# A change to a kernel

A Trainium2 kernel in raw Bass. Each change is traced through the code before it is run; then its result is given, and at the end why.

## The inputs

From the reference program:

~~~python
D_MODEL = 1024
BATCH = 1
SEQ = 256
DEPTH = 2
CHUNK = 64
N_META = 16
N_PAD = CHUNK - N_META
N_MIXERS = 2
RMS_EPS = 1e-6
L2_EPS = 1e-6
GDN_QK_HEADS = 8
GDN_V_HEADS = 16
GDN_HEAD_DIM = 128
GDN_CONV = 4
GDN_KEY_DIM = GDN_QK_HEADS * GDN_HEAD_DIM
GDN_VAL_DIM = GDN_V_HEADS * GDN_HEAD_DIM
GDN_QKV_DIM = 2 * GDN_KEY_DIM + GDN_VAL_DIM
GDN_IN = GDN_QKV_DIM + GDN_VAL_DIM + 2 * GDN_V_HEADS
ML_HEADS = 4
ML_QK_DIM = 128
ML_V_DIM = 256
ML_GATE_CAP = 15.0
ML_QK_TOT = ML_HEADS * ML_QK_DIM
ML_V_TOT = ML_HEADS * ML_V_DIM
ML_IN = 2 * ML_QK_TOT + 2 * ML_V_TOT + 2 * ML_HEADS
FFN_DIM = 2816
FFN_CONV = 3
N_GDN_LAYERS = (DEPTH + 1) // 2
N_ML_LAYERS = DEPTH // 2
MEM_LEN = 256
POOL_GROUPS = 4
POOL_WINDOWS = (2, 4, 8, 16)
POOL_WIDTH = D_MODEL // 2
POOL_GC = POOL_WIDTH // POOL_GROUPS
N_HEADS = 8
HEAD_DIM = 64
ATTN_WIDTH = N_HEADS * HEAD_DIM
IDX_HEADS = 8
IDX_DIM = 64
TOPK_MAX = 256
Q_BLOCK = 128
ATTN_SCALE = HEAD_DIM ** -0.5
MEM_HEADS = 4
MEM_HEAD_DIM = 128
def setup_inputs(seed=0):
    out = dict(first_inputs(seed))
    for name, value in second_inputs(seed + 1).items():
        if name != "x":
            out[name + "_2"] = value
    return out
def setup_inputs(seed=0):
    import zlib
    import numpy as np
    out = dict(_drawn_inputs(seed))
    spreads = {}
    factors = {'ffn_conv_b': 3.852,
     'norm_g_2': 7.088,
     'pool_scale_2': 8.0,
     'mem_norm_g_2': 8.0,
     'rel_bias_2': 2.898}
    for name, (base, spread) in spreads.items():
        noise = np.random.default_rng([zlib.crc32(name.encode()), seed]).standard_normal(out[name].shape)
        drawn = base * np.exp(spread * noise) if base else spread * noise
        out[name] = __import__('jax').numpy.asarray(drawn.astype(out[name].dtype))
    for name, factor in factors.items():
        out[name] = (out[name] * factor).astype(out[name].dtype)
    return out
~~~

## The kernel

This version passes the check below. Parts that the changes do not touch are left out, as marked.

~~~python
from contextlib import ExitStack
import numpy as np
import concourse.bass as bass
from concourse import mybir
F32 = mybir.dt.float32
F32R = mybir.dt.float32r
ALU = mybir.AluOpType
ACT = mybir.ActivationFunctionType
AX = mybir.AxisListType.X
D = 1024
KD = 8
T = 272
# ... lines 13 to 86 left out
    def inc(self, *events, by=1):
        name = SEM.get(events[0][0], events[0][0])
        self.count[name] = self.count.get(name, 0) + by
        for e in events:
            self.value[e] = (name, self.count[name])
        return (events if self.dry else self.sem(name)), by
# ... lines 93 to 95 left out
    def wait_ge(self, *event):
        if self.dry:
            self.eng.due.append(event)
            return
        name, v = self.events.value[event]
        if self.seen.get(name, 0) < v:
            self.seen[name] = v
            self.eng.wait_ge(self.events.sem(name), v)
class Clock:
    def __init__(self, fixed, each, when):
        self.at, self.done, self.fixed, self.each, self.when = 0.0, 0.0, fixed, each, when
# ... lines 107 to 113 left out
    def then_inc(self, events, by):
        self.open[-1][3].extend(events)
# ... lines 116 to 159 left out
    def take(self, n):
        if self.col == UNIT:
            self.u += 1
            self.col = 0
            self.ahead(self.u + AHEAD - 1)
        u, c = self.u, self.col
        if c >= UNIT // 4:
            self.ahead(u + AHEAD, int(c >= 3 * UNIT // 4))
        assert c + n <= UNIT
        self.col += n
        return u, c
# ... lines 171 to 174 left out
    def get(self, *key):
        if self.gate.dry:
            i = self.idle.pop(0)
            self.table[key] = i, self.free.get(i, [])
        i, free = self.table[key]
        for e in free:
            self.gate.wait_ge(*e)
        return i
    def put(self, i, *events):
        self.free[i] = list(events)
        self.idle.append(i)
# ... lines 186 to 249 left out
def build(nc, arr):
    plan = []
    with ExitStack() as ctx:
        ev = Events(ctx, nc)
        inc = ev.inc
# ... lines 255 to 261 left out
        hsT = sb("hsT", [128, KD, T])
# ... lines 263 to 272 left out
        ARENA = 25152
        base = nc.sbuf_base
        arena = sb("arena", [128, ARENA])
        arenaR = nc.alloc_sbuf_tensor_at("arenaR", [128, ARENA], F32R, offset=base)
        rx = sb("rx", [128, 4])
        psum = [ctx.enter_context(nc.psum_tensor(f"ps{i}", [128, 512], F32)) for i in range(8)]
# ... lines 279 to 281 left out
        top = [0]
        def al(*shape, r=False, at=None):
            n = 1
            for s in shape:
                n *= s
            o = top[0] if at is None else at
            v = (arenaR if r else arena)[:, o:o + n]
            if at is None:
                top[0] += n
            assert o + n <= ARENA, o + n
            if len(shape) == 2:
                v = v.rearrange("p (a b) -> p a b", a=shape[0])
            elif len(shape) == 3:
                v = v.rearrange("p (a b c) -> p a b c", a=shape[0], b=shape[1])
            return v
# ... lines 297 to 309 left out
        def four(ap, a=4):
            return ap.rearrange("p (a b) -> p a b", a=a)
# ... lines 312 to 333 left out
        top[0] = 0
        oT = al(16, T)
# ... lines 336 to 339 left out
        mark = top[0]
# ... lines 341 to 343 left out
        top[0] = mark
        ktoks = [[al(256) for _ in range(3)] for _ in range(2)]
        kT2s = [al(2, T) for _ in range(2)]
        late = [oT[:, h:h + 4, :].rearrange("p a b -> p (a b)") for h in (8, 12)]
        ktoks.append([late[0][:, 0:256], late[1][:, 544:800], late[1][:, 800:1056]])
        kT2s.append(oT[:, 12:14, :])
        vtok = al(3, 512)
        rqks = [al(3, 4) for _ in range(4)]
        sqf = sq[:, :, :].rearrange("p a b -> p (a b)")
# ... lines 353 to 369 stand in the diff
            yield from ((m, k) for m in range(3 if cuts else 0, KD) for k in range(K))
        PAIRS = (0, 2, 4, 6, 8)
        def GS(c, n, P, h=0, m=16):
            return gs[0:P, c, n * 16 + h:n * 16 + h + m]
        top[0] = 0
        fH, fL, ct = al(NF, T, r=True), al(NF, T, r=True), [al(T) for _ in range(6)]
        ftop = top[0]
        rrep = al(8, 511)
        relb = al(8)
        hot = al(512)
        hotR, relH, relL = al(512, r=True), al(8, r=True), al(8, r=True)
        top[0] = ftop
        mtop = top[0]
        memx = al(2, D)
# ... lines 384 to 387 left out
        YB = ARENA - 16 * N
        assert top[0] <= YB
        mHs, mLs = [al(KD, N, r=True, at=YB)], [al(KD, N, r=True, at=YB + KD * N)]
        top[0] = 0
# ... lines 392 to 413 left out
        top[0] = 0
# ... lines 415 to 444 left out
        mHs.append(al(KD, N, r=True, at=m2))
        mLs.append(al(KD, N, r=True, at=m1))
        xg = al(KD, N, at=m0)
# ... lines 448 to 452 left out
        def skew(at, W_):
            a = scr[0:8, 0:128, 0:W_]
            return bass.AP(a.tensor, at, [[510, 128], [128 * 511, 8], [1, W_]])
        flow, bank = [], {}
        def ps(*key):
            return psum[bank[key][0]]
        GDN_TILES = []
# ... lines 460 to 466 stand in the diff
        def splits(q):
            u, h = q // 2, q % 2
            raw = ring[:, u % NSLOT, h * HALF:(h + 1) * HALF]
            x = slice(h * HALF, (h + 1) * HALF)
            return u, raw, splitH[:, u % NSPLIT, x], splitL[:, u % NSPLIT, x]
        def tensor(pe, run, dry):
# ... lines 473 to 476 left out
            fg = Banks(w, bank, (1, 2))
# ... lines 478 to 485 left out
            def until(*name):
                while dry and name not in done:
                    yield WAIT
            def take(n, key):
                u, c = feed.take(n)
                if dry:
                    plan.append((u, c, n, key))
                if c % HALF == 0:
                    q = 2 * u + c // HALF
                    w.wait_ge(low_on(q), q)
                x = u % NSPLIT
                return splitH[:, x, c:c + n], splitL[:, x, c:c + n], u if feed.col == UNIT else None
            def signal(ins, end, *events):
                e = list(events) + ([("unit", end)] if end is not None else [])
                if e:
                    ins.then_inc(*inc(*e))
# ... lines 502 to 506 left out
            def mm3(out, h, l, x, start, stop):
                mm(out, h, x[0], start, False)
                mm(out, h, x[1], False, False)
                return mm(out, l, x[0], False, stop)
            def both(h, l, n=T):
                return lambda k: (h[:, k, 0:n], l[:, k, 0:n])
            def norm_ready(i, k, part="lo"):
                w.wait_ge("nhi" if part == "hi" else "nlop" if k // 2 % 2 and i in ("xn0", "x0") else "nlo", i, k // 2)
            def dense(name, key, cols, K, rhs, n, need, freed, m0=0):
                for m, c0 in enumerate(cols, m0):
                    b = fg.get(name, m)
                    out = psum[b][:, 0:n]
                    for k in range(K):
                        h, l, end = take(128, (*key, k * 128, c0, 128))
# ... lines 521 to 529 left out
            def narrow(name, key, c0, n, banks, i, W_, freed):
                b = banks.get(name)
                out = psum[b][:, 0:W_]
                if feed.col != UNIT:
                    for k in range(KD):
                        h, l, end = take(128, (*key, "pad", k * 128, c0, n))
# ... lines 536 to 550 left out
            def tokens(name, key, c0, h, lo, need, freed):
                bs = [fg.get(name, x) for x in range(2)]
                for k in range(KD):
                    wh, wl, end = take(512, (*key, k * 128, c0, 512))
# ... lines 555 to 597 left out
            def borrow(n):
                if dry:
                    for _ in range(n):
                        i = bg.idle.pop(0)
                        fg.put(i, *bg.free.get(i, []))
            def repay():
                if dry:
                    for i in [i for i in fg.idle if i > 2]:
                        fg.idle.remove(i)
                        bg.put(i, *fg.free[i])
# ... lines 608 to 617 left out
            def mix_sums(name, key, K, rhs, n, need, first=0):
                d = dense(name, key, [128 * m for m in range(first, KD)], K, rhs, n, need, lambda m: [("nsc", name, m)], m0=first)
                for m in range(first, KD):
                    for k in range(K):
                        next(d)
                        if m == 7 and k == 3:
                            for e in st0["free"]:
                                w.wait_ge(*e)
                            b = bg.get("nS3", name)
                            outs = (psum[0][:, 0:4], *products(name))
                            frame(psum[0][:, 0:4], True)
                            frame(ps("nS3", name)[:, 0:8], True)
                            for q, src in enumerate((sq, sc, sb2)):
                                w.wait_ge("npq", name, q, 5)
                                tally(outs[q], src[:, 0], n)
                            for q, (src, e) in enumerate(((sq, "nsq"), (sc, "nsc"), (sb2, "nsb"))):
                                w.wait_ge(e, name, 6)
                                tally(outs[q], src[:, 6], n)
                        yield
                for _ in d:
                    pass
# ... lines 639 to 671 left out
            def lead(outs, rhs, n, need):
                bs = [fg.get(*name) for name, key, freed in outs]
# ... lines 674 to 682 left out
                for j in range(4):
                    for x, (name, key, freed) in enumerate(outs):
                        for k in (2 * j, 2 * j + 1):
                            h, l, end = take(128, key(k))
# ... lines 687 to 728 left out
            def vtr(g):
# ... lines 730 to 741 left out
            def core(g):
                Q, K = qkT[g % 3][:, 0:2, :], qkT[g % 3][:, 2:4, :]
# ... lines 744 to 869 left out
            def inv(g, c):
                o, P = TT[c]
                w_, Tt = W[c], W[c]["Tt"][g % 2]
# ... lines 873 to 911 left out
            def tri(g, c):
                R, Lt, Tt = TR[c][g % 2], W[c]["Lt"][g % 2], W[c]["Tt"][g % 2]
# ... lines 914 to 969 left out
                w.wait_ge("M", g, c, 64)
# ... lines 971 to 976 left out
            def out(g, c):
# ... lines 978 to 982 left out
                w.wait_ge("At", g, c)
                for h in range(4):
                    t = mm(psum[b][0:P, h * 128:(h + 1) * 128], w_["At"][g % 2][0:P, h, :], B["vn"][0:P, h, :])
                t.then_inc(*inc(("av", g, c)))
# ... lines 987 to 1004 left out
            def gdn():
# ... lines 1006 to 1011 left out
                for ph, tiles in enumerate(GDN_TILES):
# ... lines 1013 to 1028 left out
                    for m, (kind, x) in enumerate(tiles):
                        for k in range(KD):
                            next(d)
                            if k == KD - 1:
                                yield "go"
                                yield from flush()
                                if kind == 2 and ph >= 2:
                                    yield from until("vtr", ph - 2, 2)
                                if kind == 3:
                                    if x == 0:
                                        yield from until("vuse", 1, 2)
                                    if x == 4:
                                        yield from until("vtr", 2, 2)
                                    if x % 4 == 3:
                                        late.append(x // 4)
# ... lines 1044 to 1046 left out
                    yield from flush()
                    yield "go"
                    if ph == 0:
# ... lines 1050 to 1058 stand in the diff
                borrow(2)
                up = ("ffn_w_up", layer)
                yield from lead([((name + "u", m), lambda k, m=m: (*up, k * 128, FFN_COLS[m], 128), [("fc", name, m, 2)])
                                 for m in range(3)], both(aH, aL, n), n, need)
                d = dense(name + "u", up, FFN_COLS[3:], KD, both(aH, aL, n), n, need, lambda m: [("fc", name, m, 2)], m0=3)
                for _ in d:
                    yield
                repay()
                give_back()
                def need2(k, part="lo"):
                    w.wait_ge("fLp", name, k)
                yield from (mix_sums if name == "f0" else mix_out)(
                    name, ("ffn_w_down", layer), NF, both(fH[:, :, drop:n], fL[:, :, drop:n], n - drop), n - drop, need2)
# ... lines 1072 to 1090 left out
            def mls():
# ... lines 1092 to 1112 left out
                for h in range(4):
                    yield from room(bg, 2)
                    bs = [bg.get("mqk", h, 0), bg.get("mqk", h, 1)]
# ... lines 1116 to 1160 left out
            def mlstm():
# ... lines 1162 to 1166 left out
                part = lambda name, c0, m0, m1, rhs, n, freed: dense(name, ("ml_w_in", 0), [c0 + 128 * m for m in range(m0, m1)], KD,
# ... lines 1168 to 1186 left out
                bs = [fg.get("ml", m) for m in range(3)]
                for m, k in in_turn(KD, PAIRS):
# ... lines 1189 to 1191 left out
                    h, l, end = take(128, ("ml_w_out", 0, k * 128, 128 * m, 128))
# ... lines 1193 to 1333 left out
            def second(l):
# ... lines 1335 to 1358 left out
                for k in range(KD):
                    h, lo, end = take(128, ("w_in_2", l, "dup", k * 128, 3584, 64))
# ... lines 1361 to 1382 left out
                for g in range(4):
                    h, lo, end = take(128, ("pool_w_2", l, g, 0, 0, 128))
# ... lines 1385 to 1446 left out
            def main():
                w.wait_ge("ld")
                for k in range(KD):
# ... lines 1450 to 1455 left out
                    if k == 4:
                        b = bg.get("nRb", "in")
                        w.wait_ge("irr")
                        for c, (o, P) in enumerate(TT):
                            t = mm(psum[b][:, o:o + P], dum[0:P, 4 + c:5 + c].broadcast_to([P, 128]), ident[0:P, 0:P])
                        t.then_inc(*inc(("nRb", "in")))
# ... lines 1462 to 1470 stand in the diff
                yield from until("rel")
                add_norm("f0", "mln", T)
                yield from mlstm()
# ... lines 1474 to 1476 left out
                yield from until("mem")
# ... lines 1478 to 1487 left out
        def scalar(act, run, dry):
            w = Gate(act, ev, dry)
            dums, squared = [0], []
            def split(q):
# ... lines 1492 to 1495 left out
                act.activation(hi, raw, ACT.Copy, bias=0.0, scale=1.0).then_inc(*inc(("hi", q)))
            feed = Feed(split)
            def a(out, in_, f, bias=0.0, scale=1.0, accum=None):
                return act.activation(out, in_, f, bias=bias, scale=scale, accum_out=accum)
# ... lines 1500 to 1509 left out
            def scale(i, k, hs, g, n):
                w.wait_ge("php" if k >= 6 else "ph", i, k // 2)
                a(mixT[:, k, 0:n], hs[:, k, :], ACT.Copy, scale=V("norm_w" if i != "xn0" else "ng2", g + k)).then_inc(*inc(("sca", i, k)))
            def highs(i, n, x=mixT):
                for j in range(4):
                    s = slice(2 * j, 2 * j + 2)
                    w.wait_ge("nm", i, j)
                    a(aH[:, s, 0:n], x[:, s, 0:n], ACT.Copy).then_inc(*inc(("nhi", i, j)))
# ... lines 1518 to 1523 left out
            def biases(h):
                w.wait_ge("rel", h)
                a(rrep[:, h, :], ps("rel", h)[:, 0:511], ACT.Copy).then_inc(*inc(("rrep", h)))
            def add_norm(mix, i, n):
# ... lines 1528 to 1531 left out
                if mix == "gdn":
# ... lines 1533 to 1539 left out
                    yield
            def mix_sums(name, K, n, gi, cuts=()):
                if not cuts:
# ... lines 1543 to 1548 stand in the diff
                        b = ps(name, m)[:, 0:n]
                        w.wait_ge("tile", name, m)
                        a(sq[:, m, 0:n], b, ACT.Square).then_inc(*inc(("nsq", name, m)))
                        a(mixT[:, m, 0:n], b, ACT.Copy, scale=V("norm_w", gi + m)).then_inc(*inc(("nmx", name, m)))
                        a(sc[:, m, 0:n], b, ACT.Square, scale=V("norm_w", gi + m)).then_inc(*inc(("nsc", name, m)))
                    yield
            def mix_out(name, K, n, gi):
                dummy()
                for m in range(KD):
                    for k in range(K):
                        feed.take(128)
                        if k == K - 1:
                            w.wait_ge("tile", name, m)
                            a(mixT[:, m, 0:n], ps(name, m)[:, 0:n], ACT.Copy, scale=V("norm_w", gi + m))
# ... lines 1563 to 1587 left out
            def vtr(g):
                for c, (o, P) in enumerate(TT):
                    if g:
                        w.wait_ge(*(("rr", g - 1, c) if c else ("tr", g - 1, 0)))
                    w.wait_ge("vtr", g, c)
                    a(vtok[0:P, c, :], ps("vtr", g, c)[0:P, :], ACT.Copy).then_inc(*inc(("vtok", g, c)))
                    yield
            def core(g):
                rqk = rqks[g]
                w.wait_ge("qk", g)
                if g:
                    w.wait_ge("At", g - 1, 0)
# ... lines 1600 to 1609 left out
                for j in range(2):
                    w.wait_ge("kT2p", g, j)
                    a(kT2s[g % 3][:, j, :], ps("kT2", g, j)[:, 0:T], ACT.Copy).then_inc(*inc(("kT2", g, j)))
                    yield
                for part in PARTS:
                    for c in part:
                        yield
                    for c in part:
                        P = TT[c][1]
                        w.wait_ge("E", g, c)
                        a(W[c]["E"][0:P], W[c]["E"][0:P], ACT.Exp).then_inc(*inc(("Ee", g, c)))
# ... lines 1621 to 1634 left out
                    a(W[c]["E"][0:P], four(ps("cm", g, c, s)[0:P, 0:4 * P]), ACT.Copy).then_inc(*inc(("M", g, c, s)))
# ... lines 1636 to 1639 left out
            def tri(g, c):
                R, Lt, Tt = TR[c][g % 2], W[c]["Lt"][g % 2], W[c]["Tt"][g % 2]
                w.wait_ge("Lt", g, c)
# ... lines 1643 to 1646 left out
                for s in LV[1:]:
                    w.wait_ge("cm", g, c, s)
                    a(R["M"], four(ps("cm", g, c, s)[:, 0:128]), ACT.Copy).then_inc(*inc(("M", g, c, s)))
# ... lines 1650 to 1653 left out
                    t = a(quad(R["M"], q), four(quad(ps("cm", g, c, 32), q)[:, 0:128]), ACT.Copy)
                t.then_inc(*inc(("M", g, c, 32)))
# ... lines 1656 to 1658 left out
                a(R["T64"][64:128], four(ps("cm", g, c, 64)[64:128, 0:256]), ACT.Copy).then_inc(*inc(("M", g, c, 64)))
                yield
                yield
            def out(g, c):
# ... lines 1663 to 1677 left out
                if g < 3:
                    w.wait_ge("otr", g, c)
                    a(oT[:, 4 * g:4 * g + 4, o:o + P], four(ps("otr", g, c)[:, 0:4 * P]), ACT.Copy,
                      scale=V("gnw", 0)).then_inc(*inc(("oT", g, c)))
            def gdn():
                yield
                for ph, tiles in enumerate(GDN_TILES):
# ... lines 1685 to 1697 left out
                    for m, (kind, x) in enumerate(tiles):
                        for k in range(KD):
                            feed.take(128)
                            if k == KD - 1:
                                yield
                                flush()
                                if kind < 3:
                                    if ph == 3 and m < 4:
                                        w.wait_ge("qs", 0, 2)
                                    if ph >= 2 and m >= 4:
                                        w.wait_ge("vtr", ph - 2, 2)
                                    dst = qkT[ph % 3][:, m, :] if m < 4 else vTs[ph % 2][:, m - 4, :]
                                    w.wait_ge("tile", f"gdn{ph}", m)
                                    a(dst, ps(f"gdn{ph}", m)[:, 0:T], ACT.Copy, scale=V("gconv", 4 * x + 3)).then_inc(*inc(("cv", ph, m)))
                                    if m % 4 == 3:
                                        late.append((kind, m))
                                else:
                                    gz = x // 4
                                    if x % 2:
                                        if gz < 2:
                                            w.wait_ge(*(("vtr", 2, 2) if gz else ("qs", 1, 2)))
                                        else:
                                            w.wait_ge("zg", 3 - gz)
                                            w.wait_ge("zgp", 3 - gz)
                                        w.wait_ge("tile", f"gdn{ph}", m)
# ... lines 1723 to 1740 stand in the diff
                        w.wait_ge("fc", name, m, 2)
                        a(ct[m % 6][:, 0:n], ct[m % 6][:, 0:n], ACT.Silu).then_inc(*inc(("fs", name, m)))
                    if m >= 2 and m % 2 == 0 or m == 2 * NF - 1:
                        j = (m - 1) // 2
                        w.wait_ge("fm", name, j)
                        a(fH[:, j, 0:n], ct[(2 * j + 1) % 6][:, 0:n], ACT.Copy).then_inc(*inc(("fH", name, j)))
# ... lines 1747 to 1766 left out
            def mls():
# ... lines 1768 to 1803 left out
                for h in range(2):
                    w.wait_ge("pf", 1)
                    x = hh[:, 1, h, 0:256]
                    a(x, x, ACT.Copy, scale=f8[:, 1, 5, h:h + 1]).then_inc(*inc(("hn", h)))
                yield
                for late, h in BACK:
                    s = slice(2 * h, 2 * h + 2)
                    if late:
                        w.wait_ge("hT", h, 1)
                        a(hH[:, s, :], hT[:, s, 0:NQ], ACT.Copy).then_inc(*inc(("hH", h)))
# ... lines 1814 to 1917 left out
            def second(l):
# ... lines 1919 to 1951 left out
                a(iwT[0:8, :], ps(f"iw{l}")[0:8, 0:N], ACT.Copy, scale=(64.0 ** -0.5) * (8.0 ** -0.5)).then_inc(*inc(("iwT", l)))
# ... lines 1953 to 1961 left out
                for g in range(4):
                    feed.take(128)
                    w.wait_ge("zp", l, g)
                    a(yH[0][:, g, :], zz[:, g, :], ACT.Copy).then_inc(*inc(("yHp", l, g)))
                    yield
                ng = 0
                for br in range(3):
                    for m in range(KD):
# ... lines 1970 to 1979 left out
                        for k in range(4):
                            feed.take(128)
                            if k == 3 and br == 2:
                                w.wait_ge("pm", l, 2, m)
                                a(gH[:, m, :], sq[:, m, 0:N], ACT.Copy).then_inc(*inc(("gH", l, m)))
                            yield
                        ng += 1
                for m in range(KD):
                    for k in range(KD):
                        feed.take(128)
                        if k == KD - 1:
# ... lines 1991 to 1993 left out
                            if l == 0:
                                a(xg[:, m, :], xT[:, m, :], ACT.Copy, scale=V("ng2", 8 + m)).then_inc(*inc(("sca", "x0", m)))
                            else:
                                a(sq[:, m, 0:N], xT[:, m, :], ACT.Copy, scale=V("fg2", m)).then_inc(*inc(("xs", m)))
                        yield
            def last():
# ... lines 2000 to 2002 left out
                for k2 in range(2):
                    for x in range(2):
                        o_ = fin[:, x, k2 * 512:(k2 + 1) * 512]
                        if x:
                            w.wait_ge("rx", 1)
                            w.wait_ge("fin", 1, k2)
                            a(o_, ps("fin", 1, k2)[:, :], ACT.Copy, scale=rx[:, 3:4]).then_inc(*inc(("fina", k2)))
# ... lines 2010 to 2014 left out
            def main():
# ... lines 2016 to 2020 left out
                for c, (o, P) in enumerate(TT):
                    w.wait_ge(f"xl{c}")
                    a((flat if c == 0 else sqf)[0:P, D * (c == 2):D * (c == 2) + D], xt[0:P, c, :], ACT.Square,
                      accum=dum[0:P, 1 + c:2 + c]).then_inc(*inc(("iss", c)))
                w.wait_ge("iss", 2)
                a(dum[:, 4:7], dum[:, 1:4], ACT.Sqrt, bias=V("eps", 0), scale=1.0 / D).then_inc(*inc(("irt",)))
                feed.ahead(0)
# ... lines 2028 to 2034 stand in the diff
                yield from mlstm()
                add_norm("ml", "f1n", N + 2)
# ... lines 2037 to 2044 left out
            run({"main": main, "gates": gates, "core": core, "vtr": vtr, "inv": inv, "tri": tri, "out": out, "rel": rel, "mlv": mlv, "mls": mls,
                 "mem": mem, "index": index, "heads": heads, "mheads": mheads, "att": att, "matt": matt})
        def vector(dve, run, dry):
            w = Gate(dve, ev, dry)
            def split(q):
                u, raw, hi, lo = splits(q)
                if low_on(q) == "lo_dve":
                    w.wait_ge("hi", q)
                    dve.tensor_tensor(lo, raw, hi.bitcast(F32), ALU.subtract).then_inc(*inc(("lo_dve", q)))
            feed = Feed(split)
            def tt(out, x, y, op):
                return dve.tensor_tensor(out, x, y, op)
# ... lines 2057 to 2069 left out
            def norm(i, n, x=mixT):
                root(i, n)
                r2 = bcm(rsts[RST[i]][:, 0:n], 2)
                def low(j):
                    w.wait_ge("nhi", i, j)
                    tt(pair(aL, j, n), pair(x, j, n), pair(aH, j, n).bitcast(F32), ALU.subtract).then_inc(*inc(("nlo", i, j)))
# ... lines 2076 to 2150 left out
            def mix_sums(name, K, n, hs, cuts=()):
                for m, k in in_turn(K, cuts):
                    feed.take(128)
                    if k == K - 1:
                        w.wait_ge("nmx", name, m)
                        tt(sb2[:, m, 0:n], hs[:, m, :], mixT[:, m, 0:n], ALU.mult).then_inc(*inc(("nsb", name, m)))
                    yield
# ... lines 2158 to 2200 left out
            def vtr(g):
                for c in range(3):
                    yield
            def core(g):
# ... lines 2205 to 2218 left out
                for part in PARTS:
# ... lines 2220 to 2233 left out
                    for c in part:
                        w_, P = W[c], TT[c][1]
                        Lt = w_["Lt"][g % 2] if c else w_["Lt"]
# ... lines 2237 to 2290 left out
            def inv(g, c):
                o, P = TT[c]
                w_, Tt = W[c], W[c]["Tt"][g % 2]
# ... lines 2294 to 2297 left out
                tt(w_["T"][0:P], bcm(ident[0:P, 0:P], 4), four(ps("ct", g, c)[0:P, 0:4 * P]), ALU.subtract).then_inc(*inc(("T", g, c, 1)))
# ... lines 2299 to 2314 left out
            def tri(g, c):
                R, Lt, Tt = TR[c][g % 2], W[c]["Lt"][g % 2], W[c]["Tt"][g % 2]
# ... lines 2317 to 2331 left out
                    dve.copy_predicated(R["T"], lower(s), four(ps("x1", g, c, s)[:, 0:128])).then_inc(*inc(("T", g, c, s)))
# ... lines 2333 to 2348 left out
                cp(Tt[0:64, :, 64:128], four(ps("x2", g, c, 64)[0:64, 0:256])).then_inc(*inc(("Tts", g, c, 64)))
                yield
            def out(g, c):
# ... lines 2352 to 2357 left out
                bv = four(ps("av", g, c)[0:P, :])
                w.wait_ge("av", g, c)
                if c == 0:
                    if g:
                        w.wait_ge("oT", g - 1, c)
# ... lines 2363 to 2381 left out
                if g == 3:
                    w.wait_ge("otr", g, c)
                    w.wait_ge("zs", 3)
                    stt(oT[:, 12:16, o:o + P], four(ps("otr", g, c)[:, 0:4 * P]), V("gnw", 0), zT[3][:, :, o:o + P], ALU.mult,
                        ALU.mult).then_inc(*inc(("oT3", g, c)))
            def gdn():
                yield
                for ph, tiles in enumerate(GDN_TILES):
                    late = []
                    def flush():
                        for gz in late:
                            w.wait_ge("zs", gz)
                            for c in range(3):
                                w.wait_ge("oT", gz, c)
                            buf = zT[gz]
                            o_ = oT[:, 4 * gz:4 * gz + 2, :]
                            tt(o_, o_, buf[:, 0:2, :], ALU.mult).then_inc(*inc(("zg", gz)))
                        late.clear()
                    for m, (kind, x) in enumerate(tiles):
                        for k in range(KD):
                            feed.take(128)
                            if k == KD - 1:
# ... lines 2404 to 2412 left out
                                else:
                                    gz = x // 4
                                    if x % 2 == 0:
                                        if gz < 2:
                                            w.wait_ge(*(("vtr", 2, 2) if gz else ("qs", 1, 2)))
                                        else:
                                            w.wait_ge("zg", 3 - gz)
                                            w.wait_ge("zgp", 3 - gz)
                                        w.wait_ge("tile", f"gdn{ph}", m)
# ... lines 2422 to 2435 stand in the diff
                    x = c0 // 128
                    for k in range(KD if m >= 3 else 0):
                        feed.take(128)
# ... lines 2439 to 2447 left out
                yield from (mix_sums(name, NF, n, hsT) if name == "f0" else mix_out(NF))
# ... lines 2449 to 2451 left out
            def mlv():
                w.wait_ge("vt1")
                for c, (o, P) in enumerate(TT):
                    for hf in range(2):
                        w.wait_ge("mvt", hf, c)
                        cp(vt[0:P, c, 2 * hf:2 * hf + 2, 0:256], four(ps("mvt", hf, c)[0:P, :], 2)).then_inc(*inc(("vt", hf, c)))
# ... lines 2458 to 2669 left out
            def second(l):
# ... lines 2671 to 2713 left out
                for g in range(4):
# ... lines 2715 to 2720 left out
                    tt(dst[:, g, 0:n], src[:, g, 0:n], zz[:, g, 0:n], ALU.subtract).then_inc(*inc(("pd", l, g)))
                yield from four_("zm", zmT, mixed=False)
                for g in range(4):
# ... lines 2724 to 2728 left out
                    tt(yL[0][:, g, :], zz[:, g, :], yH[0][:, g, :].bitcast(F32), ALU.subtract).then_inc(*inc(("y0", l, g)))
                    yield
                ng = 0
                for br in range(3):
                    for m in range(KD):
# ... lines 2734 to 2736 left out
                        for k in range(4):
                            feed.take(128)
                            if k == 3:
# ... lines 2740 to 2748 left out
                                if br == 2:
                                    w.wait_ge("gH", l, m)
                                    tt(gL[:, m, :], sq[:, m, 0:N], gH[:, m, :].bitcast(F32), ALU.subtract).then_inc(*inc(("gL", l, m)))
# ... lines 2752 to 2768 left out
            def main():
                def first(k):
# ... lines 2771 to 2774 left out
                def low(j):
                    w.wait_ge("nhi", "in", j)
                    tt(pair(aL, j, T), pair(mixT, j, T), pair(aH, j, T).bitcast(F32), ALU.subtract).then_inc(*inc(("nlo", "in", j)))
                for k in range(KD):
                    w.wait_ge("xt", k)
                    cp(hsT[:, k, :], ps("xt", k)[:, 0:T]).then_inc(*inc(("hs0", k)))
# ... lines 2781 to 2783 left out
                    if k > 3:
                        first(k - 4)
                for k in range(4, KD):
                    first(k)
                    if k % 2:
                        low(k // 2 - 2)
                low(2)
# ... lines 2791 to 2797 stand in the diff
                yield from mlstm()
                add_norm("ml", "f1n", N + 2, hsT[:, :, LATE:T], 48)
# ... lines 2800 to 2803 left out
            run({"main": main, "gates": gates, "core": core, "vtr": vtr, "inv": inv, "tri": tri, "out": out, "rel": rel, "mlv": mlv, "mls": mls,
                 "mem": mem, "index": index, "heads": heads, "mheads": mheads, "att": att, "matt": matt})
        def gpsimd(pool, run, dry):
            w = Gate(pool, ev, dry)
            def split(q):
                u, raw, hi, lo = splits(q)
                if low_on(q) == "lo_pool":
                    w.wait_ge("hi", q)
                    pool.tensor_tensor(lo, raw, hi.bitcast(F32), ALU.subtract).then_inc(*inc(("lo_pool", q)))
            feed = Feed(split)
            def tt(out, x, y, op):
                return pool.tensor_tensor(out, x, y, op)
            def pair(x, j, n):
                return x[:, 2 * j:2 * j + 2, 0:n]
            def norm(i, n, x=mixT):
                for j in (1, 3):
                    w.wait_ge("nhi", i, j)
                    tt(pair(aL, j, n), pair(x, j, n), pair(aH, j, n).bitcast(F32), ALU.subtract).then_inc(*inc(("nlop", i, j)))
# ... lines 2822 to 2830 left out
            def lead(tiles):
                for j in range(4):
                    for _ in range(2 * tiles):
                        feed.take(128)
# ... lines 2835 to 2840 stand in the diff
                            w.wait_ge(e, name, m)
                            if m > 1:
                                w.wait_ge("npq", name, q, m - 1)
                            tt(src[:, 0, 0:n], src[:, 0, 0:n], src[:, m, 0:n], ALU.add).then_inc(*inc(("npq", name, q, m)))
                    yield
# ... lines 2846 to 2863 left out
            def inv(g, c):
                o, P = TT[c]
                w_ = W[c]
                def mask(dst, s):
                    tt(w_[dst][0:P], w_["Lt"][0:P], lmask(s, P), ALU.mult).then_inc(*inc(("C", g, c, s)))
                w.wait_ge("Lt", g, c)
# ... lines 2870 to 2886 left out
            def tri(g, c):
                if g >= 2:
                    w.wait_ge("x2", g - 2, c, 64)
                R, Tt = TR[c][g % 2], W[c]["Tt"][g % 2]
                pool.tensor_copy(R["Tt"], bcm(C("id32"), 4)).then_inc(*inc(("Ti", g, c)))
# ... lines 2892 to 2896 left out
                tt(blocks(R["T64"], 2), spread(R["T"], 2), C("bd", 4, 2).unsqueeze(1).unsqueeze(3).broadcast_to([128, 4, 2, 32]),
                   ALU.mult).then_inc(*inc(("T64", g, c)))
# ... lines 2899 to 2903 left out
            def gdn():
                yield
                for ph, tiles in enumerate(GDN_TILES):
                    late = []
                    def flush():
                        for gz in late:
                            w.wait_ge("zs", gz)
                            for c in range(3):
                                w.wait_ge("oT", gz, c)
                            buf = zT[gz]
                            o_ = oT[:, 4 * gz + 2:4 * gz + 4, :]
                            tt(o_, o_, buf[:, 2:4, :], ALU.mult).then_inc(*inc(("zgp", gz)))
                        late.clear()
                    for m, (kind, x) in enumerate(tiles):
                        for k in range(KD):
                            feed.take(128)
                            if k == KD - 1:
                                yield
                                flush()
                                if kind == 3 and x % 4 == 3 and x // 4 < 3:
                                    late.append(x // 4)
# ... lines 2925 to 2932 stand in the diff
                        w.wait_ge("fc", name, m, 2)
                        w.wait_ge("fs", name, m - 1)
                        tt(ct[m % 6][:, 0:n], ct[(m - 1) % 6][:, 0:n], ct[m % 6][:, 0:n], ALU.mult).then_inc(*inc(("fm", name, m // 2)))
                    if m >= 2 and m % 2 == 0 or m == 2 * NF - 1:
                        j = (m - 1) // 2
                        w.wait_ge("fH", name, j)
                        tt(fL[:, j, 0:n], ct[(2 * j + 1) % 6][:, 0:n], fH[:, j, 0:n].bitcast(F32), ALU.subtract).then_inc(*inc(("fLp", name, j)))
# ... lines 2940 to 2956 left out
            def tables():
# ... lines 2958 to 2965 left out
                tt(relL[0:32, :], relb[0:32, :], relH[0:32, :].bitcast(F32), ALU.subtract).then_inc(*inc(("rcut",)))
# ... lines 2967 to 3073 left out
            def mlstm():
# ... lines 3075 to 3083 left out
                    yield
                yield from mix_sums("ml", KD, NQ, PAIRS)
            def main():
# ... lines 3087 to 3093 stand in the diff
                yield from ffn("f1", N + 2, 2)
                yield from second(0)
                yield from second(1)
            run({"main": main, "gates": gates, "core": core, "vtr": steps(3), "inv": inv, "tri": tri, "out": steps(6), "rel": rel,
# ... lines 3098 to 3143 left out
    def put(name, a, off=0):
        c[:a.shape[0], COFF[name] + off:COFF[name] + off + a.shape[1]] = a
# ... lines 3146 to 3173 left out
    def put(name, x):
        v[:x.shape[0], VOFF[name]:VOFF[name] + x.shape[1]] = x
# ... lines 3176 to 3229 left out
~~~

## The check

Each version is built for the chip and then run in the instruction-level simulator with its race detector on. The run must end, and the outputs must be finite and agree with the reference within bounds. A version can fail by a data race, a semaphore race, a deadlock, NaN or inf, wrong values, a read of memory that it has not written, or a refusal by the build. The simulator fills memory that was never written with NaN and refuses most reads of bytes that still belong to an earlier tile. The race detector takes semaphore waits and drains, with what follows from them, as order. Queue order serves between TensorE's matmuls and transposes, except in the row-tile case below; on another engine it does not order a compute instruction's write after an earlier compute instruction's read, whatever the distance. It also counts as data races, when nothing orders them, two engines on one PSUM bank and 32-partition quadrant, reads included; two matmuls from different row tiles of one tiling mode into one bank and quadrant; and two Pool instructions in which different Q7 cores both read or both write the same 16 partitions, the cores being counted from each operand's start partition. A wait on an engine's compute instruction covers its earlier compute instructions. Most reads of SBUF or PSUM bytes last written under another tensor's name are refused, padding included.

## Change 1, to the kernel above

~~~diff
--- before.py
+++ after.py
@@ -353,17 +353,22 @@
         S, junk = four(sqf[:, 1088:1600]), four(sqf[:, 1600:2112])
         small = [four(x[:, 64 * n:64 * n + 64]) for x in (ssr, rsts[0], rsts[1]) for n in range(4)]
         W = [dict(zip(("E", "Lt", "T", "Ca", "Cb"), small)) | {"At": small[5:7], "Tt": small[7:9]}]
-        TR = [None]
-        for c in (1, 2):
-            W.append({"E": four(sqf[:, 512 * c - 512:512 * c]), "Lt": [al(4, 128) for _ in range(2)],
-                      "At": [al(4, 128) for _ in range(2)], "Tt": [al(4, 128) for _ in range(2)]})
-            TR.append([{n: al(4, 32) for n in ("M", "T", "Tt")} | {"T64": al(4, 64)} for _ in range(2)])
+        W += [{"E": four(sqf[:, 512 * c - 512:512 * c]), "Lt": [], "At": [], "Tt": []} for c in (1, 2)]
+        TR = [None, [], []]
+        even = top[0]
+        for _ in range(2):
+            for c in (1, 2):
+                for n in ("Lt", "At", "Tt"):
+                    W[c][n].append(al(4, 128))
+                TR[c].append({n: al(4, 32) for n in ("M", "T", "Tt")} | {"T64": al(4, 64)})
         flat = mixT[:, :, :].rearrange("p a b -> p (a b)")
         fac = four(flat[:, 2048:2096], 3)
         vn0, oo0, oo1, oo2 = [four(flat[:, 512 * n:512 * n + 512]) for n in range(4)]
         rr, vs = al(4, 128), al(4, 128)
         RB = [{"vn": vn0, "oo": oo0}, {"vn": al(4, 128), "oo": oo1}, {"vn": al(4, 128), "oo": oo2}]
-        oH, oL = al(16, T, r=True, at=16 * T), al(16, T, r=True, at=32 * T)
+        oH = [al(4, T, r=True, at=o) for o in (24 * T, 32 * T, even, 28 * T)]
+        oL = [al(4, T, r=True, at=o) for o in (even + 4 * T, even + 8 * T, even + 12 * T, 16 * T)]
+        OLD = (0, 12, 16)
         def in_turn(K, cuts=()):
             for a_, b_ in zip(cuts, cuts[1:]):
                 yield from ((m, k) for m in range(3) for k in range(a_, b_))
@@ -460,7 +465,7 @@
         for ph in range(4):
             GDN_TILES.append([(0, 2 * ph + j) for j in range(2)] + [(1, 8 + 2 * ph + j) for j in range(2)] +
                              [(2, 16 + 4 * ph + j) for j in range(4)])
-        GDN_TILES.append([(3, 4 * gz + j) for gz in (0, 1, 3, 2) for j in range(4)])
+        GDN_TILES.append([(3, 4 * gz + j) for gz in range(4) for j in range(4)])
         FFN_COLS = [128 * (j + NF * s) for j in range(NF) for s in range(2)]
         def low_on(q):
             return "lo_pool" if q < 2 * NSPLIT or q < QGDN and q % 2 else "lo_dve"
@@ -1050,9 +1055,26 @@
                         yield from until("gates")
                     if ph < 4:
                         spawn(("core", ph))
-                for c in range(3):
-                    yield from until("out", 3, c)
+            def gdn_out():
+                bs = [fg.get("gdn", m) for m in range(3)]
+                for m, k in in_turn(16, OLD):
+                    if m >= 3:
+                        break
+                    if (m, k) == (0, 12):
+                        for c in range(3):
+                            yield from until("out", 3, c)
+                    h, l, end = take(128, ("gdn_w_out", 0, k * 128, 128 * m, 128))
+                    w.wait_ge("oL" if k < 12 else "oLp", k // 4)
+                    t = mm3(psum[bs[m]][:, 0:T], h, l, (oH[k // 4][:, k % 4, :], oL[k // 4][:, k % 4, :]), k == 0, k == 15)
+                    signal(t, end, *([("tile", "gdn", m)] if k == 15 else []))
+                    if k == 15:
+                        fg.put(bs[m], ("nsc", "gdn", m))
+                    yield
+                borrow(2)
                 give_back()
+                yield from mix_sums("gdn", ("gdn_w_out", 0), 16, lambda k: (oH[k // 4][:, k % 4, :], oL[k // 4][:, k % 4, :]), T,
+                                    lambda k, part="lo": None, first=3)
+                repay()
             def ffn(name, layer, i, n, drop):
                 need = lambda k, part="lo": norm_ready(i, k, part)
                 lend()
@@ -1462,9 +1484,7 @@
                         bg.put(b, ("nm", "in", 3))
                 feed.ahead(3)
                 yield from gdn()
-                def oneed(k, part="lo"):
-                    w.wait_ge("oL" if k < 12 else "oLp", k // 4)
-                yield from mix_sums("gdn", ("gdn_w_out", 0), 16, both(oH, oL), T, oneed)
+                yield from gdn_out()
                 add_norm("gdn", "f0n", T)
                 spawn(("rel",))
                 yield from ffn("f0", 0, "f0n", T, 0)
@@ -1543,6 +1563,10 @@
                     dummy()
                 for m, k in in_turn(K, cuts):
                     if cuts and (m, k) == (0, cuts[-2]):
+                        if name == "gdn":
+                            for c in range(3):
+                                w.wait_ge("oT3", 3, c)
+                            a(oH[3], oT[:, 12:16, :], ACT.Copy).then_inc(*inc(("oH", 3)))
                         dummy()
                     feed.take(128)
                     if k == K - 1:
@@ -1723,18 +1747,17 @@
                                         a(zT[gz][:, x % 4, :], ps(f"gdn{ph}", m)[:, 0:T], ACT.Copy).then_inc(*inc(("zc", x)))
                                     if x % 4 == 3:
                                         late.append((3, gz))
+                                    if x > 12:
+                                        g = x - 13
+                                        w.wait_ge("zg", g)
+                                        w.wait_ge("zgp", g)
+                                        w.wait_ge("vtr", 3, 2)
+                                        w.wait_ge("qs", 2, 2)
+                                        w.wait_ge("av", 2, 2)
+                                        a(oH[g], oT[:, 4 * g:4 * g + 4, :], ACT.Copy).then_inc(*inc(("oH", g)))
                             yield
                     flush()
                     yield
-                for g in range(4):
-                    x = slice(4 * g, 4 * g + 4)
-                    if g < 3:
-                        w.wait_ge("zg", 2)
-                        w.wait_ge("zgp", 2)
-                    else:
-                        for c in range(3):
-                            w.wait_ge("oT3", 3, c)
-                    a(oH[:, x, :], oT[:, x, :], ACT.Copy).then_inc(*inc(("oH", g)))
             def ffn(name, n, drop, layer):
                 def later(m):
                     if m >= 0 and m % 2 == 0:
@@ -2028,7 +2051,7 @@
                 highs("in", T)
                 feed.ahead(3)
                 yield from gdn()
-                yield from mix_sums("gdn", 16, T, 8)
+                yield from mix_sums("gdn", 16, T, 8, OLD)
                 add_norm("gdn", "f0n", T)
                 yield from ffn("f0", T, 0, 0)
                 add_norm("f0", "mln", T)
@@ -2422,14 +2445,13 @@
                                         cp(zT[gz][:, x % 4, :], b[:, 0:T]).then_inc(*inc(("zd", x)))
                                     if x % 4 == 3 and gz < 3:
                                         late.append(gz)
+                                    if x > 12:
+                                        g = x - 13
+                                        w.wait_ge("oH", g)
+                                        tt(oL[g], oT[:, 4 * g:4 * g + 4, :], oH[g].bitcast(F32), ALU.subtract).then_inc(*inc(("oL", g)))
                             yield
                     flush()
                     yield
-                for g in range(3):
-                    x = slice(4 * g, 4 * g + 4)
-                    w.wait_ge("oH", g)
-                    w.wait_ge("oT3", 3, 2)
-                    tt(oL[:, x, :], oT[:, x, :], oH[:, x, :].bitcast(F32), ALU.subtract).then_inc(*inc(("oL", g)))
             def ffn(name, n, layer):
                 yield from lead(3)
                 for m, c0 in enumerate(FFN_COLS):
@@ -2791,7 +2813,7 @@
                 low(3)
                 feed.ahead(3)
                 yield from gdn()
-                yield from mix_sums("gdn", 16, T, hsT)
+                yield from mix_sums("gdn", 16, T, hsT, OLD)
                 add_norm("gdn", "f0n", T, hsT, 16)
                 yield from ffn("f0", T, 0)
                 add_norm("f0", "mln", T, hsT, 32)
@@ -2835,6 +2857,9 @@
                     yield
             def mix_sums(name, K, n, cuts=()):
                 for m, k in in_turn(K, cuts):
+                    if name == "gdn" and (m, k) == (0, 12):
+                        w.wait_ge("oH", 3)
+                        tt(oL[3], oT[:, 12:16, :], oH[3].bitcast(F32), ALU.subtract).then_inc(*inc(("oLp", 3)))
                     feed.take(128)
                     if k == K - 1 and 1 <= m <= 5:
                         for q, (src, e) in enumerate(((sq, "nsq"), (sc, "nsc"), (sb2, "nsb"))):
@@ -2925,8 +2950,6 @@
                             yield
                     flush()
                     yield
-                w.wait_ge("oH", 3)
-                tt(oL[:, 12:16, :], oT[:, 12:16, :], oH[:, 12:16, :].bitcast(F32), ALU.subtract).then_inc(*inc(("oLp", 3)))
             def ffn(name, n, drop):
                 def later(m):
                     if m >= 0 and m % 2:
@@ -3087,7 +3110,7 @@
                 pool.memset(dum[:, 1:7], 1.0).then_inc(*inc(("one",)))
                 feed.ahead(3)
                 yield from gdn()
-                yield from mix_sums("gdn", 16, T)
+                yield from mix_sums("gdn", 16, T, OLD)
                 tables()
                 yield from ffn("f0", T, 0)
                 yield from mlstm()
~~~

### Trace

1. The hunks in order.
- W/TR: the arena order changes. Parity 0 of both chunks comes first, starting at `even`, then parity 1. `oH` and `oL` become four pieces each, and `OLD = (0, 12, 16)` is added.
- GDN_TILES: z groups run 0,1,2,3 instead of 0,1,3,2.
- TensorE: `gdn_out` opens three fg banks, runs tiles 0..2 with the k cut at 12, then `borrow(2)`, `give_back`, `mix_sums(first=3)`, `repay`. The `until out 3` moves to (0,12), and `main` calls `gdn_out`.
- ScalarE: the `oH[3]` copy moves to (0,12). `oH[0..2]` move to x = 13, 14, 15. The old tail loop goes.
- VectorE: `oL[0..2]` move to x = 13..15 and their tail loop goes, with its `oT3` wait.
- Pool: `oL[3]` moves to (0,12) and its tail goes.
- Three `mix_sums` calls gain OLD.

2. Space and the new aliases. T = 272, so 4T = 1088. One parity holds 2*3*512 = 3072 for Lt/At/Tt and 2*(3*128+256) = 1280 for TR, giving 4352 = 16T. The four pieces `oH[2]`, `oL[0]`, `oL[1]`, `oL[2]` at `even`, +4T, +8T, +12T fill parity 0 exactly and never touch parity 1, which group 3 uses. The total allocation is unchanged. Space closes.

3. Where is `even`? The allocations between `mark` and `even` are ktoks 2*3*256 = 1536, kT2s 2*2*272 = 1088, vtok 1536 and rqks 48, in sum 4208. The allocations just before `mark` are left out. After `even` come 2*4352 for the parities, rr and vs 1024, and two vn of 512, in sum 10752. The assert `o + n <= ARENA` (25152) gives even <= 14400. Is there a lower bound? `oH[1]` at 32T..36T is guarded by `vtr 3,2`, which fits `vTs[1]` ending at 36T = 9792, so `mark` is at least 9792 and `even` at least 14000. The range is therefore 14000 to 14400.

4. Are the parity 0 buffers dead when written? ScalarE at x = 13 waits `vtr 3,2`, `qs 2,2` and `av 2,2`. The `av` matmul reads `At` of group 2. A wait on it covers the earlier TensorE instructions, and the writers of Lt, Tt and TR feed those. VectorE writes `oL[0]` only after `w.wait_ge("oH", g)`, so it inherits the order. This closes for group 2 data.

5. Low addresses. `oH[0]` (24T) fits `qkT[2]`, covered by `qs 2,2`. `oH[3]` (28T) fits the z buffer of groups 1 and 2. ScalarE already waited `zg 2` and `zgp 2` at x = 15. `oL[3]` (16T) fits `qkT[0]`, last used by group 3. Pool waits `oH 3`, which follows `oT3 3,2`. The alias table itself is left out, and these placements rest on the printed waits.

6. The z order. At x = 8 VectorE flushes group 1 (`zg 1`) before asking for `zg 1` itself. At x = 12 it flushes group 2, and group 3 takes the buffer of group 0, flushed at x = 4. `zg 0..2` all exist before x = 13..15. Group 3's silu now comes in the last flush, and VectorE's `out(3)` waits `zs 3`. Could `out(3)` be queued before the z copies of group 3? TensorE's scheduling lines are left out, so this stays unproved and is not counted.

7. Weight order. `in_turn(16, OLD)` gives m 0..2 with k 0..11, then m 0..2 with k 12..15, then m 3..7 in full. `gdn_out` breaks at m = 3 and `mix_sums(first=3)` continues with m = 3, so all four engines take 48 + 80 = 128 blocks in the same order. The keys have the same form. TensorE waits `oL` 0,1,2 for k 0..11 and `oLp` 3 for k 12..15. Each of those follows the matching oH. Start is at k = 0 and stop at k = 15 in separate banks, so no group's accumulate bits are cleared by another. Values close.

8. Banks. Three are opened, each put back with `nsc`. Two more are borrowed after `out 3` has ended, and bank 0 is given back before `mix_sums` uses `psum[0]` with its `st0["free"]` waits. The helper bodies are partly left out, but in `ffn` too bank 0 is given back before `mix_sums`. No fault shows.

9. How long do the new operands live? Tiles 3..7 read every k, so `oL[2]` (k = 8..11) is read until tile 7. It occupies even+3264 .. even+4352, that is 17264..18352, or at the upper bound 17664..18752. Formerly oL ended at 48T = 13056.

10. What is next written there? The FFN layout starts at 0: fH 22*272 = 5984, fL to 11968, ct to 13600 = `ftop`. Then rrep takes 13600..17688, relb 17688..17696, hot 17696..18208, hotR 18208..18720, relH to 18728, relL to 18736. The old oH/oL ended below 13600, so these tables never met them. Now relb and hot overlap `oL[2]` for every `even` in range.

11. When are those written? Pool runs `yield from mix_sums("gdn", 16, T, OLD)` and then `tables()`, before `ffn`. In Pool's `mix_sums` the waits on nsq, nsc and nsb are under `1 <= m <= 5`, for tiles up to 5. Nothing printed for tiles 6 and 7 makes Pool wait on TensorE. `feed.take` can hold Pool only for a weight slot, which is freed by earlier units and not by the last matmuls of tile 7.

12. Could rrep be safe? ScalarE writes it after `rel`, whose matmuls follow all of `gdn_out` on TensorE, so that part closes. The table writes do not go through `rel`: `tables` reads relb and makes relH and relL as inputs to `rel`. Its reading of relb is printed. The lines that fill relb and hot are left out (2958 to 2965), so a wait there cannot be excluded. The old layout needed only the dead W/TR buffers, which Pool's wait on `oH 3` gave, and the diff adds no wait there.

13. The conflict by hand: Pool passes m = 5 once VectorE and ScalarE have handled tile 5. TensorE then still has tiles 6 and 7, each with `mm3(... oL[2] ...)` at k = 8..11. Filling relb (32 rows) and hot writes columns 17688..18208 across those reads. Engines run independently, and the only order is a semaphore.

14. Weighing. The waits at x = 13..15 close the reuse of parity 0, the riskiest writes during the z phase. The late z group 3 is a possible cycle but unproved. The first fault supported by the numbers is the table build over `oL[2]` while tiles 6 and 7 of `gdn_w_out` still read it, with no printed wait joining Pool to those matmuls. The forecast is a data race, with the left-out lines of `tables` as the remaining doubt.

Verdict before the run: it fails with a data race (chance of passing: 30 in 100).

### Result

The version failed with a data race.

~~~text
RaceCondition: Single-core race (core 0)
WRITE(arena) without proper synchronization with prior op READ(arenaR_51) which is PE instruction #3356, but this WRITE is only synchronized with PE instructions through #3330. The current op is SDMA packets on SWDGE queue 0 (qPoolDynamic) engines 0,1,2,3,4,5,6,7,8,9,10,11,12,13,14,15 (#0 on engine 0).
Prior Instruction I-12520 :  PE Matmult out=[dt.float32@ps5_set:[[512, 128], [1, 272]]] in=[dt.float32r@arenaR_51_set+17648:[[25152, 128], [1, 272]], dt.float32r@splitH_set+2048:[[5120, 128], [1, 128]]] start_tensor_calc=False stop_tensor_calc=False tile_size=(128, 128) tile_position=(0, 0) 
Current Instruction I-301 :  PL DMACopy out=[dt.float32@arena_set+17688:[[25152, 32], [1, 8]]] in=[dt.float32@rel_bias_2_set:[[8, 32], [1, 8]]] queue=qPoolDynamic mode=Copy oob_is_err=True cce_op=AluOpType.bypass single_packet=False ant_dge_precooked=False  update:S[s_rb]+=16
~~~

## Trying a fix

Steps 9 to 13 found this: Pool's relb copy at 17688 overwrites `oL[2]` at 17648, so `even` is 14384. PE #3356 lies 26 after #3330, which fits tile 6, k = 8, with tile 5 the last covered. Pool needs a wait on tile 7 before `tables()`.

~~~diff
--- before.py
+++ after.py
@@ -3112,4 +3112,5 @@
                 yield from gdn()
                 yield from mix_sums("gdn", 16, T, OLD)
+                w.wait_ge("tile", "gdn", 7)
                 tables()
                 yield from ffn("f0", T, 0)
~~~

The last matmul of tile 7 follows every read of `oL[2]`, so relb, hot, hotR, relH and relL, which end at 18736, are all written after it. Pool has issued its `npq` sums and taken all 128 blocks by then, so no cycle is visible, and no space or count changes. The scores' `rrep` already follows through `rel`. The doubt is a later fault in the left-out lines that this race hid. Chance of passing: 84 in 100.

The patched version passed the check.

The run confirms that ordering Pool behind tile 7 removes the race; the patched version was not run on a chip. This cures the fault, and gives up the overlap of the table build with tiles 6 and 7. The head of `tables` would serve as well. "so `even` is 14384" does not follow from the columns alone: 14112 fits too, with k = 9, and the instruction count decides. That every table is written inside `tables` is a guess at left-out lines.

## Why change 1 failed

The rule is the architecture page's in the Trainium skill: engines run independently, and unsynchronised access to the same memory is a real hazard. Before the change no order was needed against these reads, because `oL` ended at 13056, below the tables. Pool's own waits reach only `1 <= m <= 5`. A chip could multiply bias bytes instead of `oL[2]`.

The trace in hindsight. Steps 9 to 13 decided it, with the right piece, columns, missing wait and tiles. Recounted: 4352 = 16T, 4208, 10752, the range 14000 to 14400, and `relb` at 17688.

Step 12's doubt is settled for `relb`: a Pool-queue DMA fills it, with no wait covering tile 6. The possible cycle of step 6 did not occur, since the patched version passes with the same z order. Steps 3, 5 and 8 rested partly on left-out lines, for the `mark` bound, the alias table and the bank helpers. A race of `hot` with `oL[2]` was not reported; the added wait orders it too, if `tables` fills it.

To carry over. When a change moves long-lived operands to a new place in a hand-laid arena, check the next phase's buffers at those columns, and whether the engine or DMA queue that fills them is ordered, directly or through another engine, after the last reader and not only after an earlier tile.
